# A change to a kernel

A Trainium2 kernel in Tile. Each change is traced through the code before it is run; then its result is given, and at the end why.

## The inputs

From the reference program:

~~~python
D_MODEL = 1024
BATCH = 1
SEQ = 1024
DEPTH = 1
HEAD_DIM = 64
ATTN_WIDTH = D_MODEL // 2
N_ATTN_HEADS = ATTN_WIDTH // HEAD_DIM
REC_WIDTH = D_MODEL - ATTN_WIDTH
REC_BLOCKS = 8
REC_BLOCK = REC_WIDTH // REC_BLOCKS
MIX_WIDTH = ATTN_WIDTH + REC_WIDTH
IN_WIDTH = 3 * ATTN_WIDTH + 2 * REC_WIDTH
REC_CONV = 4
LRU_C = 8.0
D_FF = 3 * D_MODEL
FFN_CONV = 3
WINDOW_DILATIONS = ((128, 1), (512, 4), (2048, 16))
BLOCK = 128
ROPE_THETA = 10000.0
EPS = 1e-6
NEG_INF = -1e30
kernel_name = "hybrid_dilated_attn_rglru_convffn"
_first_inputs = setup_inputs
_narrow_inputs = setup_inputs
~~~

The reference program's inputs, by name, type and shape:

~~~text
x: float32 [1, 1024, 1024]
positions: int32 [1, 1024]
g_mix: float32 [1, 1024]
w_in: float32 [1, 1024, 2560]
q_norm_g: float32 [1, 64]
k_norm_g: float32 [1, 64]
rec_conv_w: float32 [1, 4, 512]
rec_conv_b: float32 [1, 512]
w_rg: float32 [1, 8, 64, 64]
b_rg: float32 [1, 8, 64]
w_ig: float32 [1, 8, 64, 64]
b_ig: float32 [1, 8, 64]
lru_lambda: float32 [1, 512]
g_attn_out: float32 [1, 512]
g_rec_out: float32 [1, 512]
w_out: float32 [1, 1024, 1024]
g_ffn: float32 [1, 1024]
w_up: float32 [1, 1024, 6144]
ffn_conv_w: float32 [1, 3, 6144]
ffn_conv_b: float32 [1, 6144]
w_down: float32 [1, 3072, 1024]
~~~

## The kernel

This version passes the check below. Parts that the changes do not touch are left out, as marked.

~~~python
from contextlib import ExitStack
import concourse.bass as bass
import concourse.tile as tile
from concourse import mybir
from concourse._compat import with_exitstack
F32 = mybir.dt.float32
F32R = mybir.dt.float32r
I32 = mybir.dt.int32
AF = mybir.ActivationFunctionType
OP = mybir.AluOpType
AX = mybir.AxisListType
PSUM = bass.MemoryType.PSUM
P = 128
S = 1024
D = 1024
NK = D // P
NT = S // P
H = 8
HD = 64
W = 512
DFF = 3072
NF = DFF // P
EPS = 1e-6
MAGIC = 12582912.0
# ... lines 25 to 28 left out
PI = 3.1415925
E1 = 2.718281828459045
V_GMIX, V_GFFN, V_GATT, V_GREC = 0, 8, 16, 20
V_RCW, V_RCB, V_BRG, V_BIG, V_LAM = 24, 40, 44, 48, 52
V_FCW, V_FCB = 56, 200
NVEC = 248
NW2 = 10
NRAW = 3
C_ID, C_ONE = 0, 128
C_MASK, C_MID, C_SEL, C_BLK, C_FREQ = 256, 768, 896, 1024, 1028
NCST = 1088
@with_exitstack
def layer_kernel(ctx, tc, xN, xB, xP, pos, vec, qkg, cst, w_in, w_rg, w_ig, w_out, w_up, w_down, out):
    nc = tc.nc
    V, A, G, T = nc.vector, nc.scalar, nc.gpsimd, nc.tensor
    def pool(name, side="left", space=bass.MemoryType.SB):
        st = ctx.enter_context(ExitStack())
        p = st.enter_context(tc.tile_pool(name=name, bufs=1, space=space, side=side, reuse_waits="tile"))
        return p, st
# ... lines 48 to 50 left out
    py, py_close = pool("py")
    dr = ctx.enter_context(tc.tile_pool(name="dr", bufs=1, space=bass.MemoryType.DRAM))
    edge, _ = pool("edge", "right")
    edge.tile([P, 120], F32, name="edge")
# ... lines 55 to 60 left out
    def big(p, tag, bufs, dt=F32):
        return p.tile([P, S], dt, name=tag, tag=tag, bufs=bufs)
    nw2 = [0]
    attn = [False]
    def w2():
        nw2[0] += 1
        second = nw2[0] % NW2 >= NW2 - 2 and not attn[0]
        t = pw.tile([P, 2, W], F32R, name="w2", tag="w2b" if second else "w2", bufs=2 if second else NW2 - 2)
        return t[:, 0, :], t[:, 1, :]
    def stg():
        return py.tile([P, 2, W], F32R, name="stg", tag="stg", bufs=2)
    def mm(name="mm"):
        return cur[0].tile([P, S], F32, name=name, tag="mm", bufs=nmm[0])
    def sm(name="sm"):
        return cur[0].tile([P, W], F32, name=name, tag="sm", bufs=2)
    def cols(n, name, bufs=2):
        return sp.tile([P, n], F32, name=name, tag=name, bufs=bufs)
    def load_piece(src):
        raw = pw.tile([P, W], F32, name="raw", tag="raw", bufs=NRAW)
        nc.sync.dma_start(out=raw, in_=src)
        return raw
    def split_piece(raw, get=None, eng=None):
        hi, lo = get or w2()
        A.activation(hi, raw, AF.Copy)
        (eng or V).tensor_tensor(lo, raw, hi.bitcast(F32), op=OP.subtract)
        return hi, lo
    def mm3(dst, wh, wl, xh, xl, first, last):
        T.matmul(dst, wh, xh, start=first, stop=False)
        T.matmul(dst, wh, xl, start=False, stop=False)
        T.matmul(dst, wl, xh, start=False, stop=last)
    CH = [slice(0, 512), slice(512, 1024)]
    def blocked(x):
        return x.rearrange("p (q r i) -> p q r i", r=4, i=32)
    def natural(x):
        return x.rearrange("p (q i r) -> p q r i", r=4, i=32)
    consts = cp.tile([P, 2 * P], F32, name="consts")
    tabs_ = py.tile([P, NCST - 2 * P], F32, name="tabs")
    vecs = cp.tile([P, NVEC], F32, name="vecs")
    qkgs = cp.tile([P, 2 * HD], F32, name="qkgs")
    posi = cp.tile([P, NT], I32, name="posi")
# ... lines 101 to 107 left out
    def vc(base, i):
        return vecs[:, base + i:base + i + 1]
    mh = cp.tile([P, 1], F32, name="mh")
    V.memset(mh, -0.5)
    warm = cp.tile([P, 1], F32, name="warm")
    A.activation(warm, mh, AF.Tanh)
    nc.sync.dma_start(out=vecs, in_=vec)
    def win_src(k, g):
        return w_in[k * P:(k + 1) * P, g * W:(g + 1) * W]
# ... lines 117 to 144 left out
    def rstd_cols(src, n, scale, name, bufs=2):
        ms = cols(n, name + "_m", bufs)
        V.tensor_scalar(ms, src, scale, EPS, op0=OP.mult, op1=OP.add)
        r = cols(n, name, bufs)
        G.tensor_tensor(r, ms, mh.to_broadcast([P, n]), op=OP.pow)
        return r
    def stat_cols(s2, p=None):
        p = sm("stat") if p is None else p
        for t in range(NT):
            T.matmul(p[:, t:t + 1], s2[:, t * P:(t + 1) * P], ones[:, 0:1], start=True, stop=True)
        return p
    def dg_tile(dt=F32):
        return py.tile([P, W], dt, name="dg", tag="dg", bufs=2)
    def rows_of(r, dst):
        for c in range(2):
            p = sm("rows")
            dg = dg_tile()
            V.tensor_tensor(dg.rearrange("p (t j) -> p t j", j=P), ident.unsqueeze(1).to_broadcast([P, 4, P]),
                            r[:, c * 4:(c + 1) * 4].unsqueeze(2).to_broadcast([P, 4, P]), op=OP.mult)
            T.matmul(p, ones, dg, start=True, stop=True)
            A.activation(dst[:, CH[c]], p, AF.Copy)
# ... lines 166 to 192 left out
    def proj_f(w, f, name):
        p = mm(name)
        for k in range(NK):
            for c in range(2):
                mm3(p[:, CH[c]], w[k][0][:, f * P:(f + 1) * P], w[k][1][:, f * P:(f + 1) * P],
                    xh[k][:, CH[c]], xl[k][:, CH[c]], k == 0, k == NK - 1)
        return p
# ... lines 200 to 229 left out
            def gb(o):
                return gs[:, o:o + 32].unsqueeze(1).to_broadcast([P, NT, 32])
# ... lines 232 to 238 left out
    for i, wsrc in enumerate((w_rg, w_ig)):
        gw = pw.tile([P, 4, P], F32, name="raw", tag="raw", bufs=NRAW)
# ... lines 241 to 257 left out
    base = cp.tile([P, 1], F32, name="base")
# ... lines 259 to 281 left out
    def rec_evac(f, p):
        xs[f] = big(pa, "xr", 4)
        if f == 0:
            y = big(pr, "cv", 5)
            A.activation(y, p, AF.Copy)
            p = y
        V.tensor_tensor(natural(xs[f]), blocked(p), blocked(rB), op=OP.mult)
    def rec_conv(f):
        x, y = xs[f], big(pr, "cv", 5)
        A.activation(y, x, AF.Identity, bias=vc(V_RCB, f), scale=vc(V_RCW, 3 * 4 + f))
        for j in (1, 2, 3):
            V.scalar_tensor_tensor(y[:, j:], x[:, 0:S - j], vc(V_RCW, (3 - j) * 4 + f), y[:, j:],
                                   op0=OP.mult, op1=OP.add)
        hi, lo = big(pr, "cv", 5, F32R), big(pr, "cv", 5, F32R)
        A.activation(hi, y, AF.Copy)
        V.tensor_tensor(lo, y, hi.bitcast(F32), op=OP.subtract)
        xc[f] = (y, hi, lo)
# ... lines 299 to 318 left out
    def rec_scan(f):
        t, ti, e = late[f]
        A.activation(e, e, AF.Sqrt, scale=-1.0)
        V.tensor_tensor(ti, ti, e, op=OP.mult)
        V.tensor_tensor_scan(e, t, ti, 0.0, op0=OP.mult, op1=OP.add)
        A.activation(gl[f], gl[f], AF.Gelu_apprx_tanh)
        G.tensor_tensor(gl[f], gl[f], e, op=OP.mult)
    def gr_evac(f, p):
        g = big(py, "gl", 4)
        V.tensor_tensor(natural(g), blocked(p), blocked(rB), op=OP.mult)
        gl[f] = g
# ... lines 330 to 342 left out
    def pieces(g):
        return [split_piece(load_piece(win_src(k, g)), eng=G if g == 1 and k % 2 else None) for k in range(NK)]
    def proj_t(w, tp, name):
        p = mm(name)
        for k in range(NK):
            for j in range(2):
                ts = slice((2 * tp + j) * P, (2 * tp + j + 1) * P)
                o = p[:, CH[j]]
                T.matmul(o, xh[k][:, ts], w[k][0], start=k == 0, stop=False)
                T.matmul(o, xl[k][:, ts], w[k][0], start=False, stop=False)
                T.matmul(o, xh[k][:, ts], w[k][1], start=False, stop=k == NK - 1)
        return p
    def qk_norm_rope(p, tp, tab, last=False):
        y, sq = big(pa, "xr", 4), big(pa, "ga", 4)
        for j in range(2):
# ... lines 358 to 365 left out
        for j in range(2):
# ... lines 367 to 372 left out
            V.tensor_tensor(yj, yj, ta[:, t:t + 1, :].to_broadcast([P, H, HD]), op=OP.mult)
        (V if last else G).tensor_tensor(y, y, sq, op=OP.add)
        return y
    stores = {n: [dr.tile([P, 2, S], F32R, name=f"{n}{f}") for f in range(4)] for n in "kq"}
    def to_feature(ys, half, name, get=None, bank=None, before=None):
        for f in range(4):
            if before:
                before(f)
            p = (bank or sm)("tr")
            for j in range(4):
                T.transpose(p[:, j * P:(j + 1) * P], ys[j // 2][:, (j % 2) * W + f * P:(j % 2) * W + (f + 1) * P], ident)
            st = (get or stg)()
            A.activation(st[:, 0, :], p, AF.Copy)
            V.tensor_tensor(st[:, 1, :], p, st[:, 0, :].bitcast(F32), op=OP.subtract)
            nc.scalar.dma_start(out=stores[name][f][:, :, CH[half]].bitcast(F32), in_=st.bitcast(F32))
    vs = [None] * NT
    def v_evac(p, t):
        v = big(pr, "cv" if t < 5 else "lt", 5 if t < 5 else 3, F32R).rearrange("p (h d) -> p h d", d=P)
        r = rcol[:, t:t + 1]
        pv_ = p.rearrange("p (h d) -> p h d", d=HD)
        A.activation(v[:, :, 0:HD], pv_, AF.Copy, scale=r)
        V.scalar_tensor_tensor(v[:, :, HD:P], pv_, r, v[:, :, 0:HD].bitcast(F32), op0=OP.mult, op1=OP.subtract)
        vs[t] = v
# ... lines 396 to 443 left out
    def split_big(src, hi, lo, g=None, eng=None):
        if g is None:
            A.activation(hi, src, AF.Copy)
            (eng or V).tensor_tensor(lo, src, hi.bitcast(F32), op=OP.subtract)
        else:
            A.activation(hi, src, AF.Copy, scale=g)
            V.scalar_tensor_tensor(lo, src, g, hi.bitcast(F32), op0=OP.mult, op1=OP.subtract)
    mixr = []
    x2d = [dr.tile([P, S], F32, name=f"x2d{t}") for t in range(NT)]
    def wo_src(f, c):
        return w_out[f * P:(f + 1) * P, c * W:(c + 1) * W]
    def wo_tile():
        return pb.tile([P, W], F32, name="wo", tag="wo", bufs=1)
    st3 = {}
    def stacks(h):
        f, r = h // 2, slice((h % 2) * 64, (h % 2 + 1) * 64)
        if h < 2:
            st3[h] = [big(pk, "xa", 16, F32R) if h else big(pq, "se", 3, F32R) for _ in range(3)]
            G.memset(st3[h][2][64:128, :].bitcast(F32), 0.0)
        qs, kd, kl = st3[h % 2]
        nc.gpsimd.dma_start(out=kd[0:64, :], in_=stores["k"][f][r, 0, :])
        nc.gpsimd.dma_start(out=kd[64:128, :], in_=stores["k"][f][r, 0, :])
        nc.gpsimd.dma_start(out=kl[0:64, :], in_=stores["k"][f][r, 1, :])
        nc.gpsimd.dma_start(out=qs[0:64, :], in_=stores["q"][f][r, 0, :])
        nc.gpsimd.dma_start(out=qs[64:128, :], in_=stores["q"][f][r, 1, :])
        return qs, kd, kl
    def tp_tile():
        return pb.tile([P, W], F32, name="t", tag="t", bufs=3)
    def swap_in(src):
        x = cols(16, "sx", 3)
        V.tensor_tensor(x.rearrange("p (c b) -> p c b", b=4), src.unsqueeze(2).to_broadcast([P, 4, 4]),
                        blk.unsqueeze(1).to_broadcast([P, 4, 4]), op=OP.mult)
        return x
    def swap_mm(x):
        p = tp_tile()
        T.matmul(p[:, 0:16], sel, x, start=True, stop=True)
        return p
    def swap_out(p):
        y = cols(16, "sy", 3)
        V.tensor_tensor(y.rearrange("p (c b) -> p c b", b=4), p[:, 0:16].rearrange("p (c b) -> p c b", b=4),
                        blk.unsqueeze(2).to_broadcast([P, 4, 4]), op=OP.mult)
        d = cols(4, "sd", 6)
        V.tensor_reduce(out=d, in_=y.rearrange("p (c b) -> p b c", b=4), axis=AX.X, op=OP.add)
        return d
    K0 = [0, 0, 0, 0, 3, 4, 4, 4]
    UNITS = [None, (0, 1), (2,), (3,), (4, 5), (6,), (7,)]
    GROUPS = [[(q, 0) for q in range(4)], [(q, 1) for q in range(1, 4)], [(2, 2), (3, 2), (3, 3), (4, 3)],
# ... lines 491 to 493 left out
    def head_start(h):
        if h % 2 == 0:
            ls[h // 2] = cols(16, "l")
        qm = pw.tile([P, W], F32R, name="qm", tag="raw", bufs=NRAW)
        (A.copy if h < 3 else G.tensor_copy)(qm.rearrange("p (r q i) -> p q r i", r=4, i=32), blocked(sts[h][0][:, CH[1]]))
        hd[h] = {"loc": {}, "nm": cols(8, "nm", 3), "nmm": cols(4, "nmm", 3), "lm": cols(4, "lm", 3), "qm": qm}
    def score(h, u):
        d = hd[h]
        qs, kd, kl = sts[h]
        p = pb.tile([P, W], F32, name="s", tag="s", bufs=2)
# ... lines 504 to 518 left out
    def mask_min(h, u):
        d = hd[h]
        p = d.pop(("s", u))
        x = pq.tile([P, W], F32, name="p", tag="pmid" if u == 0 else "p", bufs=2 if u == 0 else 6)
# ... lines 523 to 536 left out
    def all_min(h, u):
        if u >= 4:
            d = hd[h]
            q0, q1 = UNITS[u][0], UNITS[u][-1] + 1
            V.tensor_tensor(d["nm"][:, q0:q1], d["nm"][:, q0:q1], d["nmb"][:, q0 - 4:q1 - 4], op=OP.min)
    def row_exp(h, u):
        d = hd[h]
        for qb in UNITS[u]:
            x, c0, n = d["loc"][qb]
            i = qb * 2 + h % 2
            A.activation(x[:, c0:c0 + n], x[:, c0:c0 + n], AF.Exp, bias=d["nm"][:, qb:qb + 1], scale=-1.0,
                         accum_out=ls[h // 2][:, i:i + 1])
    def mid_exp(h, r):
        d = hd[h]
        c = slice(r * P, (r + 1) * P)
        A.activation(d["pm"][:, c], d["pm"][:, c], AF.Exp, bias=d["nmc"][:, r:r + 1], scale=-1.0,
                     accum_out=d["lm"][:, r:r + 1])
    def turn(h, g):
        d = hd[h]
        p = tp_tile()
        for n, (q, k) in enumerate(GROUPS[g]):
            x, c0 = (d["pm"], k * P) if q is None else (d["loc"][q][0], d["loc"][q][1] + (k - K0[q]) * P)
            T.transpose(p[:, n * P:(n + 1) * P], x[:, c0:c0 + P], ident)
        d["t", g] = p
    def p_hi(h, g):
        d, n = hd[h], len(GROUPS[g]) * P
        d["x", g] = w2()
        A.activation(d["x", g][0][:, 0:n], d["t", g][:, 0:n], AF.Copy)
    def p_lo(h, g):
        d, n = hd[h], len(GROUPS[g]) * P
        hi, lo = d["x", g]
        V.tensor_tensor(lo[:, 0:n], d.pop(("t", g))[:, 0:n], hi[:, 0:n].bitcast(F32), op=OP.subtract)
    def p_v(h, g):
        d = hd[h]
        def pv(k, g, a, n, c0, first=False, last=False):
            for m in range(2):
                T.matmul(d["o"][:, c0:c0 + n], vs[k][:, h, :], d["x", g][m][:, a:a + n],
                         start=first and m == 0, stop=last and m == 1)
        if g in (0, 3):
            d["o"] = pb.tile([P, W], F32, name="o", tag="o", bufs=2)
# ... lines 577 to 580 left out
        elif g == 2:
            pv(2, 2, 0, 256, 256)
            pv(3, 2, 256, 128, 384, last=True)
        elif g == 3:
            pv(4, 3, 0, 512, 0, first=True)
# ... lines 586 to 596 left out
    def out_copy(h):
        t = pw.tile([P, W], F32, name="ot", tag="raw", bufs=NRAW)
        A.activation(t[0:64, :], hd[h]["o"][64:128, :], AF.Copy)
        hd[h]["ot"] = (hd[h]["o"], t)
    def out_add(h, c):
        f, i = h // 2, h % 2
        o, t = hd[h].pop("ot")
        if i == 0 and c == 0:
            af[f] = big(pk, "xa", 16)
        V.tensor_tensor(natural(af[f][i * 64:(i + 1) * 64, CH[c]]), blocked(o[0:64, :]), blocked(t[0:64, :]), op=OP.add)
    def swap_l(h):
        lb = swap_out(hd[h]["x3"])
        l4 = ls[h // 2].rearrange("p (q i) -> p i q", i=2)[:, h % 2, 4:8]
        V.tensor_tensor(l4, l4, lb, op=OP.add)
    lbs = {}
    def inv_l(f, cs=range(2)):
        if cs[0] == 0:
            lbs["r"] = cols(16, "rl")
            V.reciprocal(lbs["r"], ls[f])
        rl = lbs["r"]
        for c in cs:
            lbs[c] = dg_tile()
            V.tensor_copy(lbs[c].rearrange("p (a d) -> p a d", d=HD), rl[:, c * 8:(c + 1) * 8].unsqueeze(2).to_broadcast([P, 8, HD]))
    def inv_turn(c):
        p = tp_tile()
        for j in range(4):
            T.transpose(p[:, j * P:(j + 1) * P], lbs[c][:, j * P:(j + 1) * P], ident)
        lbs[c] = p
    def inv_mul(f, c):
        a = natural(af[f][:, CH[c]])
        V.tensor_tensor(a, a, blocked(lbs.pop(c)), op=OP.mult)
    def inv_sq(f, c):
        if f == 0:
            if c == 0:
                s2a.append(big(pk, "xa", 16))
            A.activation(s2a[0][:, CH[c]], af[f][:, CH[c]], AF.Square)
        else:
            sq = dg_tile()
            A.activation(sq, af[f][:, CH[c]], AF.Square)
            G.tensor_tensor(s2a[0][:, CH[c]], s2a[0][:, CH[c]], sq, op=OP.add)
    def mix_r(f):
        mixr.append((big(pk, "xa", 16, F32R), big(pk, "xa", 16, F32R)))
        A.activation(mixr[f][0], gl[f], AF.Copy)
    def mix_r_lo(f):
        V.tensor_tensor(mixr[f][1], gl[f], mixr[f][0].bitcast(F32), op=OP.subtract)
    def mix_a(f):
        n = 2 * f
        t = [big(pr, "cv" if n + m < 5 else "lt", 5 if n + m < 5 else 3, F32R) for m in range(2)]
        mixa.append(t)
        split_big(af[f], *t, g=vc(V_GATT, f))
    fl = {}
    fw, fraw = {}, {}
    def fill_weights(c, f):
        fraw[c, f] = load_piece(wo_src(4 + f, c))
    def fill_weights2(c, f):
        t = pw.tile([P, 2, W], F32, name="wr", tag="w2", bufs=NW2 - 2)
        for i in range(2):
            nc.sync.dma_start(out=t[:, i, :], in_=wo_src(4 + f + i, c))
            fraw[c, f + i] = t[:, i, :]
    def fill_split(c, f):
        t = big(py, "gl", 4, F32R)
        fw[f] = split_piece(fraw.pop((c, f)), (t[:, 0:W], t[:, W:2 * W]))
    def fill_load(n):
        c, t = divmod(n, NT)
        fl[n] = pq.tile([P, W], F32, name="xf", tag="xf", bufs=2)
        nc.sync.dma_start(out=fl[n], in_=xN[t * P:(t + 1) * P, CH[c]])
    def fill_mm(n, part):
        t = n % NT
        if part == 0:
            fl["p", n] = wo_tile() if n < 14 else pb.tile([P, W], F32, name="wf", tag="s", bufs=2)
        for i in range(4 * part, 4 * part + 4):
            f, m = divmod(i, 3)
            x, w = ((0, 0), (1, 0), (0, 1))[m]
            T.matmul(fl["p", n], mixr[f][x][:, t * P:(t + 1) * P], fw[f][w], start=i == 0, stop=i == 11)
    def fill_add(n):
        c, t = divmod(n, NT)
        x = fl.pop(n)
        V.tensor_tensor(x, x, fl.pop(("p", n)), op=OP.add)
        nc.sync.dma_start(out=x2d[t][:, CH[c]], in_=x)
    fo, wa = {}, {}
    def wa_load(f, c):
        wa[f, c] = load_piece(wo_src(f, c))
    def wa_split(f, c):
        t = pw.tile([P, 2, W], F32R, name="wa", tag="w2b", bufs=2) if (f, c) in ((2, 1), (3, 1)) else None
        wa[f, c] = split_piece(wa[f, c], t is not None and (t[:, 0, :], t[:, 1, :]))
    def wo_mm(p, t, f, c):
        w = wa[f, c]
        ts = slice(t * P, (t + 1) * P)
        for m, (x, k) in enumerate(((0, 0), (1, 0), (0, 1))):
            T.matmul(p, mixa[f][x][:, ts], w[k], start=f == 0 and m == 0, stop=f == 3 and m == 2)
    def first_mm(i, f, c):
        if (i, c) not in fo:
            fo[i, c] = pb.tile([P, W], F32, name="wa", tag=("s", "o" if c else "wo")[i == 0], bufs=2 if i or c else 1)
        wo_mm(fo[i, c], 4 * i, f, c)
    v4 = []
    def v_stream():
        ps4 = [tp_tile(), wo_tile()] + [pb.tile([P, W], F32, name="o", tag="o", bufs=2) for _ in range(2)]
        ps4 = [ps4[i] for i in (0, 2, 3, 1)]
        for k in range(NK):
            for j in (1, 2, 3, 0):
                ts = slice((4 + j) * P, (5 + j) * P)
                for n, (x, w) in enumerate(((xh[k], wv[k][0]), (xl[k], wv[k][0]), (xh[k], wv[k][1]))):
                    T.matmul(ps4[j], x[:, ts], w, start=k == 0 and n == 0, stop=k == NK - 1 and n == 2)
                    yield
        v4.extend(ps4)
    def run(gen, n):
        for _ in range(n):
            if next(gen, 0) == 0:
                break
    yv = []
    def y_load(r):
        y = stg() if r < 2 else pw.tile([P, 2, W], F32R, name="yv", tag="w2b", bufs=2)
        y = y.rearrange("p a w -> p (a w)")
        for k in range(4):
            nc.gpsimd.dma_start(out=y[32 * k:32 * (k + 1), :], in_=vs[k][32 * r:32 * (r + 1)].rearrange("p h d -> p (h d)"))
        yv.append(y.rearrange("p (h d) -> p h d", d=P))
    NS, V0, VN = 7, 51, 5
    ENG = {mybir.EngineType.PE, mybir.EngineType.DVE, mybir.EngineType.Activation, mybir.EngineType.Pool}
# ... lines 715 to 720 left out
    pq.tile([P, W], F32, name="p", tag="p", bufs=6)
    pq.tile([P, W], F32, name="p", tag="pmid", bufs=2)
    with tc.manual_schedule(engines=ENG):
# ... lines 724 to 867 left out
        R = H - 1
# ... lines 869 to 912 left out
    HK, AR = NK // 2, 8
    B11, B21, B22, T1, T2, T3, T4 = range(7)
    px, _ = pool("px")
    th = {i: [px.tile([P, HK, W], F32R, name=f"t{n}{i}", tag=f"{i}{n}") for n in "hl"] for i in (B11, B21, T2, T1, T3, B22)}
    pt, pt_close = pool("pt")
    raw1 = pt.tile([P, HK, W], F32, name="raw1")
    raw2 = pt.tile([P, HK, W], F32, name="raw2")
    def xh_tile(name):
        return pt.tile([P, S], F32, name=name, tag=name, bufs=2)
    def col(t):
        return slice(t % HK * P, (t % HK + 1) * P)
    def wo_in(n):
        xi.append(xh_tile("x2"))
        nc.sync.dma_start(out=xi[n], in_=x2d[ORDER[n]])
    def x2_sum(n):
        t, x, h = ORDER[n], xi[n], xh_tile("h2")
        for c in range(2):
            V.scalar_tensor_tensor(x[:, CH[c]], po[n][c], ra[:, t:t + 1], x[:, CH[c]], op0=OP.mult, op1=OP.add)
        ss = cols(1, "ssf")
        A.activation(h, x, AF.Square, accum_out=ss)
        nc.scalar.dma_start(out=out[t * P:(t + 1) * P, :], in_=x)
        hs.append((h, ss))
    def x2_norm(n):
        h, ss = hs[n]
        rf = rstd_cols(ss, 1, 1.0 / D, "rf")
        A.activation(h, xi[n], AF.Copy, scale=rf)
        if n + 2 < NT:
            wo_in(n + 2)
    def put(i, src, t):
        hi, lo = (x[:, :, col(t)] for x in th[i])
        A.activation(hi, src, AF.Copy)
        V.tensor_tensor(lo, src, hi.bitcast(F32), op=OP.subtract)
    def piece(name):
        return pw.tile([P, W], F32, name=name, tag="raw", bufs=NRAW).rearrange("p (k s) -> p k s", k=HK)
    def turn_token(n):
        trs[n] = []
        for half in range(2):
            p = bank("tr", "z" if n != 5 else "yx"[half])
            for k in range(HK):
                T.transpose(p[:, k * P:(k + 1) * P], hs[n][0][:, (half * HK + k) * P:(half * HK + k + 1) * P], ident)
            trs[n].append(p.rearrange("p (k s) -> p k s", k=HK))
    def blocks(n):
        t = ORDER[n]
        r1, r2 = raw1[:, :, col(t)], raw2[:, :, col(t)]
        new = (r1, r2) if t < HK else (piece("b12"), piece("b22"))
        for half, b in enumerate(new):
            g = vecs[:, V_GFFN + half * HK:V_GFFN + (half + 1) * HK].unsqueeze(2).to_broadcast([P, HK, P])
            V.tensor_tensor(b, trs[n][half], g, op=OP.mult)
        if t < HK:
            src[n] = [(B11, r1), (B21, r2)]
            return
        b12, b22 = new
        V.tensor_tensor(r1, b12, r1, op=OP.subtract)
        t2 = piece("t2")
        V.tensor_tensor(t2, b22, r1, op=OP.subtract)
        t3 = pt.tile([P, W], F32, name="t3", tag="bt").rearrange("p (k s) -> p k s", k=HK)
        V.tensor_tensor(t3, b22, b12, op=OP.subtract)
        V.tensor_tensor(r2, r2, t2, op=OP.subtract)
        src[n] = [(T1, r1), (T2, t2), (T3, t3), (B22, b22)]
    def factors(n):
        for i, b in src[n]:
            put(i, b, ORDER[n])
    xi, hs, po, trs, src = [], [], [[fo[i, 0], fo[i, 1]] for i in range(2)], {}, {}
    ORDER = (0, 4, 1, 5, 2, 6, 3, 7)
    for n in range(2):
        wo_in(n)
    ENGP = {mybir.EngineType.PE, mybir.EngineType.DVE}
    with tc.manual_schedule(engines=ENGP):
        for n in range(2):
            x2_sum(n)
        for n in range(2):
            x2_norm(n)
    psb_close.close()
    ps, ps_close = pool("psC", space=PSUM)
    def bank(name, tag="z"):
        return ps.tile([P, W], F32, name=name, tag=tag, bufs=2 if tag == "z" else 3)
    for tag in "yzx":
        bank(tag, tag)
    g_d = [dr.tile([P, S], F32, name=f"g{ft}") for ft in range(NF)]
    P1, P2, P3, P4, P5, P6, P7 = range(1, 8)
    RIGHT = {P1: B11, P2: B21, P3: B22, P4: T4, P5: T1, P6: T2, P7: T3}
    AHEAD = 3
    aw, ws, acc, us, pm = {}, {}, {}, {}, []
    def ar_tile(name):
        return pm[0].tile([P, W], F32, name=name, tag="ar", bufs=AR)
    def load_w(i, n):
        c, up = n % 2, n // 2
        a = pw.tile([P, W], F32, name="aw", tag="raw", bufs=NRAW) if up and i else ar_tile("aw")
        nc.sync.dma_start(out=a, in_=w_up[up * NF + i, :, CH[c]])
        return a
    def sums(i):
        a = aw.setdefault(i, [])
        a.extend(load_w(i, j) for j in range(len(a), 4))
        a11, a12, a21, a22 = a
        s1 = ar_tile("s1")
        G.tensor_tensor(s1, a21, a22, op=OP.add)
        G.tensor_tensor(a21, a11, a21, op=OP.subtract)
        V.tensor_tensor(a11, s1, a11, op=OP.subtract)
        V.tensor_tensor(a12, a12, a11, op=OP.subtract)
        aw[i] = {P6: a11, P3: a12, P7: a21, P4: a22, P5: s1}
    def left_factor(i, n):
        a = aw.setdefault(i, [])
        if n in (P1, P2):
            if i < AHEAD:
                r = pt.tile([P, W], F32, name="ap", tag="ap", bufs=2)
                nc.sync.dma_start(out=r, in_=w_up[i, :, CH[n == P2]])
                ws[i, n] = split_piece(r)
                return
            a.append(load_w(i, len(a)))
        if n == P5 and i:
            sums(i)
        ws[i, n] = split_piece(a[-1] if n in (P1, P2) else aw[i][n])
    def product(i, n):
        b = {P1: "y", P6: "y", P7: "y", P4: "y", P2: "x", P5: "z", P3: "z"}[n]
        first = n in (P1, P2, P5)
        if first:
            acc[i, b] = bank(b, b)
        wh, wl = ws.pop((i, n))
        xh_, xl_ = th[RIGHT[n]]
        for k in range(HK):
            q = slice(k * P, (k + 1) * P)
            for m, (w, x) in enumerate(((wh, xh_), (wh, xl_), (wl, xh_))):
                T.matmul(acc[i, b], w[:, q], x[:, k, :], start=first and k == 0 and m == 0,
                         stop=k == HK - 1 and m == 2, skip_group_check=not first)
    def wo_token(n):
        po.append([bank("wo", b) for b in ("yy", "yx", "xx")[(n - 2) % 3]])
        for f in range(4):
            for c in range(2):
                wo_mm(po[n][c], ORDER[n], f, c)
    SEQ = """W2 R0 E0 X2 O0 Y2 W3 R1 E1 X3 O1 Y3 W4 R2 E2 X4 O2 Y4 W5 R3 E3 X5 O3 Y5 W6 R4 E4 X6 O4 Y6 L0 L1 W7 R5 X7
        R6 E6 O6 Y7 M0 M1 E5 O5 L2 L3 R7 E7 M2 M3 L4 L5 S0 F0 O7 F1 M4 M5"""
    step = {"W": wo_token, "X": x2_sum, "Y": x2_norm, "R": turn_token, "E": blocks, "O": factors, "S": sums,
            "F": lambda n: left_factor(0, (P5, P6)[n]), "L": lambda n: left_factor(n // 2, (P1, P2)[n % 2]),
            "M": lambda n: product(n // 2, (P1, P2)[n % 2])}
    with tc.manual_schedule(engines=ENGP):
        for x in SEQ.split():
            step[x[0]](int(x[1]))
            if x == "W7":
                pr_close.close()
                pm_, _ = pool("pm", "right")
                pm.append(pm_)
                ar_tile("aw")
                th[T4] = [pm_.tile([P, HK, W], F32R, name=f"t{m}6", tag=f"{T4}{m}") for m in "hl"]
        for t in range(HK, NT):
            put(T4, raw2[:, :, col(t)], t)
    pt_close.close()
    pu, _ = pool("pu", "right")
    def u_tile():
        return pu.tile([P, S], F32, name="u", tag="u", bufs=4)
    def after(i, n):
        y, x, z = (acc.get((i, b)) for b in "yxz")
        if n == P1:
            us[i] = [u_tile()]
        if n == P7:
            us[i].append(u_tile())
        u1, u2 = (us[i] + [None])[:2]
        if n == P1:
            A.activation(u1[:, CH[0]], y, AF.Copy)
        if n == P2:
            V.tensor_tensor(u1[:, CH[0]], u1[:, CH[0]], x, op=OP.add)
        if n == P6:
            A.activation(u1[:, CH[1]], y, AF.Copy)
        if n == P7:
            A.activation(u2[:, CH[1]], y, AF.Copy)
            V.tensor_tensor(u2[:, CH[1]], u2[:, CH[1]], z, op=OP.add)
        if n == P4:
            A.activation(u2[:, CH[0]], y, AF.Copy)
        if n == P3:
            V.tensor_tensor(u1[:, CH[1]], u1[:, CH[1]], z, op=OP.add)
    def conv_start(u, ft):
        y = pu.tile([P, S], F32, name="yg", tag="yg", bufs=2) if ft < NF else pu.tile([P, S], F32, name="yu", tag="yu")
        A.activation(y, u, AF.Identity, bias=vc(V_FCB, ft), scale=vc(V_FCW, 2 * 48 + ft))
        return y
    def conv_step(y, u, ft, j):
        V.scalar_tensor_tensor(y[:, j:], u[:, 0:S - j], vc(V_FCW, (2 - j) * 48 + ft), y[:, j:],
                               op0=OP.mult, op1=OP.add)
    def gated_parts(i):
        u1, u2 = us.pop(i)
        yu, yg = conv_start(u2, NF + i), conv_start(u1, i)
        for y, u, ft in ((yu, u2, NF + i), (yg, u1, i)):
            for j in (1, 2):
                yield 1
                conv_step(y, u, ft, j)
        yield 1
        gate(i, yu, yg)
        yield 0
    def gated(i):
        u1, u2 = us.pop(i)
        y = []
        for u, ft in ((u2, NF + i), (u1, i)):
            y.append(conv_start(u, ft))
            for j in (1, 2):
                conv_step(y[-1], u, ft, j)
        gate(i, *y)
    def gate(i, yu, yg):
        A.activation(yg, yg, AF.Gelu_apprx_tanh)
        G.tensor_tensor(yg, yg, yu, op=OP.mult)
        nc.gpsimd.dma_start(out=g_d[i], in_=yg)
    def step_up(i, n):
        if i < NF:
            if (i, n) not in ws:
                left_factor(i, n)
            product(i, n)
            after(i, n)
    KP = 3
    DORDER = (P2, P1, P6, P5, P7, P3, P4)
    NQ = 7 * NF // (2 * KP)
    pairs, held, lf, dn = {}, {}, {}, {}
    slots = {i: [(px, f"{i}{m}") for m in "hl"] for i in th}
    slots[T4] = [(pm[0], f"{T4}{m}") for m in "hl"]
    free = slots[B11] + slots[B21][0:1] + slots[T2] + slots[T3][0:1] + slots[T4][1:2] + slots[B22]
    ring = slots[B21][1:2] + slots[T1]
    sums_at, nring = [], [0]
    def in_slot(s, shape, name, dt=F32):
        return s[0].tile(shape, dt, name=name, tag=s[1])
    def chunk(c):
        return range(c * KP, min((c + 1) * KP, NF // 2))
    def pair_load(c, m):
        for j in chunk(c):
            held[j, m] = free.pop(0)
            t = in_slot(held[j, m], [P, 2, S], "blk")
            nc.sync.dma_start(out=t[:, 0, :], in_=g_d[2 * j + m])
            nc.sync.dma_start(out=t[:, 1, :], in_=w_down[(2 * j + m) * P:(2 * j + m + 1) * P, :])
            for i, x in enumerate("gw"):
                for h in range(2):
                    pairs.setdefault(j, {})[x, m, h] = t[:, i, CH[h]]
    def pair_free(c, m):
        free.extend(held.pop((j, m)) for j in chunk(c))
    def units(q):
        r = (0, 1)[q % 2] if q < 7 else (2, 1, 0)[q % 3]
        if r == 0:
            return w2(), w2()
        if r == 1:
            t = in_slot(ring[nring[0] % 3], [P, 4, W], "fx", F32R)
            nring[0] += 1
            return (t[:, 0, :], t[:, 1, :]), (t[:, 2, :], t[:, 3, :])
        fs = []
        for _ in range(2):
            k = next(PU)
            t = pu.tile([P, S], F32R, name="fx", tag=k, bufs=BUFS[k])
            fs.append((t[:, CH[0]], t[:, CH[1]]))
        return fs
    def down_sums(j, n):
        d = pairs[j]
        a11, a21, a12, a22 = (d.get(("g", m, c)) for m in range(2) for c in range(2))
        b11, b12, b21, b22 = (d.get(("w", m, c)) for m in range(2) for c in range(2))
        if n == P6 and not sums_at:
            for k in (slots[T3][1], slots[T4][0]):
                t = in_slot(k, [P, 4, W], "st")
                sums_at.extend(t[:, i, :] for i in range(4))
        if n in (P6, P5, P3, P4):
            s2, t2 = sums_at[j % KP * 2:j % KP * 2 + 2]
        def diff(o, x, y, op=OP.subtract):
            V.tensor_tensor(o, x, y, op=op)
            return o
        if n == P2:
            return a12, b21
        if n == P1:
            return a11, b11
        if n == P6:
            diff(a21, a11, a21)
            diff(s2, a22, a21)
            diff(b11, b12, b11)
            return s2, diff(t2, b22, b11)
        if n == P5:
            return diff(a11, a11, s2, OP.add), b11
        if n == P7:
            return a21, diff(b12, b22, b12)
        if n == P3:
            return diff(a12, a12, s2), b22
        return a22, diff(b21, b21, t2)
    def down_factors(q, j):
        if q < NQ:
            j += q // 7 * KP
            l, r = down_sums(j, DORDER[q % 7])
            ul, ur = units(q)
            lf[q, j] = split_piece(l, ul), split_piece(r, ur)
    def early_factors():
        raws = []
        for j in range(KP):
            l, r = ar_tile("l"), ar_tile("r")
            nc.sync.dma_start(out=l, in_=g_d[2 * j + 1][:, CH[0]])
            nc.sync.dma_start(out=r, in_=w_down[(2 * j + 1) * P:(2 * j + 2) * P, CH[0]])
            raws.append((l, r))
        for j, (l, r) in enumerate(raws):
            lf[0, j] = split_piece(l), split_piece(r)
    def down_bank(q, i):
        b = "x" if DORDER[q % 7] in (P2, P5, P3) else "y"
        if (b, i) not in dn:
            dn[b, i] = bank("dn", b if i < 3 else "z")
        return dn[b, i]
    def down_mm(q, i):
        p, first, c = down_bank(q, i), DORDER[q % 7] in (P2, P1, P5), q // 7 * KP
        for j in range(c, c + KP):
            l, r = lf[q, j]
            for m, (x, w) in enumerate(((0, 0), (1, 0), (0, 1))):
                T.matmul(p, l[x][:, i * P:(i + 1) * P], r[w], start=first and j == c and m == 0,
                         stop=j == c + KP - 1 and m == 2, skip_group_check=not first)
    def down_out(q, i):
        h, c = {P2: (0, 0), P1: (0, 0), P6: (0, 1), P5: (1, 1), P7: (1, 1), P3: (0, 1), P4: (1, 0)}[DORDER[q % 7]]
        t = h * HK + i
        e = ar_tile("ev")
        A.activation(e, down_bank(q, i), AF.Copy)
        nc.gpsimd.dma_start(out=out[t * P:(t + 1) * P, CH[c]], in_=e, accum_op=OP.add)
    for i in range(AHEAD):
        after(i, P1)
        after(i, P2)
    last = NF - 1
    for i in range(last):
        for d, n in ((0, P5), (0, P6), (0, P7), (1, P1), (0, P4), (1, P2), (0, P3)):
            if d == 0 or i + 1 >= AHEAD:
                step_up(i + d, n)
        gated(i)
    BUFS = {"u": 4, "yg": 2, "yu": 1}
    PU = iter(["u", "u", "u", "u", "yg", "yg", "yu"] * 8)
    for n in (P5, P6, P7):
        left_factor(last, n)
    early_factors()
    for n in (P4, P3):
        left_factor(last, n)
    pair_load(0, 0)
    LATE, end = {(3, 3), (4, 1), (4, 3), (5, 1), (5, 3), (6, 1)}, gated_parts(last)
    with tc.manual_schedule(engines=ENGP | {mybir.EngineType.Activation}):
        product(last, P5)
        for i, n in enumerate((P6, P7, P4, P3)):
            product(last, n)
            if n != P3:
                after(last, n)
            if n == P4:
                pair_load(0, 1)
            for x in (((1, 0),), ((1, 1), (1, 2)), ((2, 0),), ((2, 1),))[i]:
                down_factors(*x)
            down_mm(0, i)
        after(last, P3)
        for q in range(1, NQ):
            if q % 7 == 3:
                pair_load(q // 7 + 1, 1)
            if q % 7 == 4:
                pair_free(q // 7, 0)
                pair_load(q // 7 + 1, 0)
            if q % 7 == 5:
                pair_free(q // 7, 1)
            for i in range(HK):
                if (q, i) in LATE:
                    next(end)
                down_mm(q, i)
                down_out(q, i)
                if q == 1:
                    down_out(0, i)
                    down_factors(*((2, 2) if i == 0 else (3, i - 1)))
                elif i < KP:
                    down_factors(q + 2, i)
def _consts():
    import numpy as np
    c = np.zeros((P, NCST), np.float32)
    s = np.arange(S)
    tok = s // P * P + s % 32 * 4 + s % P // 32
    def logc(delta):
        cnt = ((delta >= 0) & (delta <= 128)).astype(np.int64)
        cnt += (delta >= 0) & (delta <= 512) & (delta % 4 == 0)
        cnt += (delta >= 0) & (delta <= 2048) & (delta % 16 == 0)
        return np.where(cnt > 0, -np.log(np.maximum(cnt, 1)), 1e30)
    c[:, C_MASK:C_MASK + 4 * P] = logc(tok[384:512, None] - tok[None, 0:512])
    g = np.arange(P)
    mid = logc(512 + 4 * (g[:, None] - g[None, :]))
    mid[0:32, 96:128] = 1e30
    c[:, C_MID:C_MID + P] = mid
    c[:, C_SEL:C_SEL + P] = g[:, None] % 32 == g[None, :] % 32
    c[:, C_BLK:C_BLK + 4] = g[:, None] // 32 == np.arange(4)[None, :]
    c[:, C_ID:C_ID + P] = np.eye(P)
    c[:, C_ONE:C_ONE + P] = 1.0
    c[:, C_FREQ:C_FREQ + 32] = (np.float32(10000.0) ** (-np.arange(32, dtype=np.float32) / np.float32(32)))[None, :]
    return c
def kernel(**inputs):
    import numpy as np
    import concourse.bacc as bacc
    from concourse.bass_utils import run_bass_kernel_spmd
    a = {k: np.asarray(v) for k, v in inputs.items()}
    def col(v):
        v = v.reshape(-1, P)
        return np.ascontiguousarray(v.T)
    vec = np.concatenate([
        col(a["g_mix"][0]), col(a["g_ffn"][0]), col(a["g_attn_out"][0]), col(a["g_rec_out"][0]),
        col(a["rec_conv_w"][0]), col(a["rec_conv_b"][0]), col(a["b_rg"][0]), col(a["b_ig"][0]),
        col(a["lru_lambda"][0]), col(a["ffn_conv_w"][0]), col(a["ffn_conv_b"][0])], axis=1)
    qkg = np.broadcast_to(np.concatenate([a["q_norm_g"][0], a["k_norm_g"][0]])[None, :], (P, 2 * HD))
    ins = {
        "xN": a["x"][0],
        "xB": a["x"][0].reshape(NT, 32, 4, D).transpose(0, 2, 1, 3).reshape(S, D),
        "xP": a["x"][0].T.reshape(D, NT, 32, 4).transpose(0, 1, 3, 2).reshape(D, S),
        "pos": a["positions"][0].reshape(NT, 32, 4).transpose(0, 2, 1).reshape(NT, P).T,
        "vec": vec,
        "qkg": qkg,
        "cst": _consts(),
        "w_in": a["w_in"][0],
        "w_rg": a["w_rg"][0],
        "w_ig": a["w_ig"][0],
        "w_out": a["w_out"][0],
        "w_up": a["w_up"][0].reshape(8, P, 48, P).transpose(2, 1, 0, 3).reshape(48, P, 1024),
        "w_down": a["w_down"][0],
    }
    ins = {k: np.ascontiguousarray(v) for k, v in ins.items()}
    nc = bacc.Bacc("TRN2", target_bir_lowering=False, num_devices=1, dynamic_dma_scratch_size=4096)
    arrays, args = {}, []
    for k, v in ins.items():
        arrays[f"in_{k}_dram"] = v
        args.append(nc.dram_tensor(f"in_{k}_dram", v.shape, mybir.dt.from_np(v.dtype), kind="ExternalInput").ap())
    args.append(nc.dram_tensor("out_0_dram", (S, D), F32, kind="ExternalOutput").ap())
    with tile.TileContext(nc, schedule_with_timeline_sim=True) as tc:
        layer_kernel(tc, *args)
    r = run_bass_kernel_spmd(nc, [arrays], core_ids=[0])
    return np.ascontiguousarray(r.results[0]["out_0_dram"])[None]
~~~

## The check

Each version is built for the chip and then run in the instruction-level simulator with its race detector on. The run must end, and the outputs must be finite and agree with the reference within bounds. A version can fail by a data race, a semaphore race, a deadlock, NaN or inf, wrong values, a read of memory that it has not written, or a refusal by the build. The simulator fills memory that was never written with NaN and refuses most reads of bytes that still belong to an earlier tile. Tile gives a tile its slot at its first write; tiles of one tag take their slots in the order in which the code first writes them, while other ready work may be reordered; a deadlock over slots is found when the kernel is built. The race detector takes semaphore waits and drains, with what follows from them, as order. Queue order serves between TensorE's matmuls and transposes, except in the row-tile case below; on another engine it does not order a compute instruction's write after an earlier compute instruction's read, whatever the distance. It also counts as data races, when nothing orders them, two engines on one PSUM bank and 32-partition quadrant, reads included; two matmuls from different row tiles of one tiling mode into one bank and quadrant; and two Pool instructions in which different Q7 cores both read or both write the same 16 partitions, the cores being counted from each operand's start partition. A wait on an engine's compute instruction covers its earlier compute instructions. Most reads of SBUF or PSUM bytes last written under another tensor's name are refused, padding included.

## Change 1, to the kernel above

~~~diff
--- before.py
+++ after.py
@@ -1139,7 +1139,7 @@
     def pair_free(c, m):
         free.extend(held.pop((j, m)) for j in chunk(c))
     def units(q):
-        r = (0, 1)[q % 2] if q < 7 else (2, 1, 0)[q % 3]
+        r = (0, 1)[q % 2] if q < 14 else (0, 1, 2)[q % 3]
         if r == 0:
             return w2(), w2()
         if r == 1:
@@ -1231,7 +1231,7 @@
     for n in (P4, P3):
         left_factor(last, n)
     pair_load(0, 0)
-    LATE, end = {(3, 3), (4, 1), (4, 3), (5, 1), (5, 3), (6, 1)}, gated_parts(last)
+    LATE, end = {(8, 3), (9, 3), (10, 1), (10, 3), (11, 1), (12, 3)}, gated_parts(last)
     with tc.manual_schedule(engines=ENGP | {mybir.EngineType.Activation}):
         product(last, P5)
         for i, n in enumerate((P6, P7, P4, P3)):
~~~

### Trace

1. Hunk by hunk.
   - Hunk 1 alters `units(q)`. For q < 14 it now alternates w2 (r = 0) and ring (r = 1). From 14 on it uses `(0, 1, 2)[q % 3]` instead of `(2, 1, 0)[q % 3]`. The tags touched are "w2"/"w2b", the three `ring` slots, and in pool `pu` "u" (4), "yg" (2) and "yu" (1).
   - Hunk 2 moves the six `next(end)` calls of `gated_parts(last)` from (3,3)..(6,1) to (8,3), (9,3), (10,1), (10,3), (11,1), (12,3). It touches the tiles u1, u2, yu and yg of i = 23, and `g_d[23]`.

2. What each `next(end)` runs. The first, at (8,3), runs `conv_start` for yu and yg, then yields. The second to fifth each run one `conv_step`: (9,3) and (10,1) on yu, (10,3) and (11,1) on yg. The sixth, at (12,3), runs `gate`: Gelu on yg on ScalarE, `G.tensor_tensor(yg, yg, yu)`, then `nc.gpsimd.dma_start(out=g_d[i], in_=yg)`. There are six entries for six stages, so the count is right.

3. Is `g_d[23]` written before its read? NQ = 7*24/6 = 28. Row 23 is j = 11, m = 1, in chunk 3. `pair_load(q // 7 + 1, 1)` gives chunk 3 at q = 17. The gate at q = 12 comes first in the code, so the DRAM dependency is an ordinary read after write. This closes.

4. Does alternation for q = 7..13 overfill the ring or w2? At step 5, `down_factors(7, 0)` asks for the ring slot of `lf[5, 0]`, still read by `down_mm(5, 1)` to `down_mm(5, 3)`. Those TensorE instructions use factors already split and banks whose `down_out` calls precede them on ScalarE, so they can finish and let the split go on. Step 3 with units(5) has the same shape, and its TensorE work likewise waits on nothing later. For w2, units(8) follows units(6) with six tiles each; the six of q = 6 are read by `down_mm(6, ·)`, which again needs no later ScalarE instruction. No cycle here.

5. When are the pu slots first taken over? `PU` is consumed only for r = 2. For q < 14 r is never 2; 14 % 3 = 2 gives r = 2. So units(14) is the first, called by `down_factors(q + 2, i)` at q = 12, with i = 0, 1, 2. In each trip `next(end)`, `down_mm` and `down_out` come before it.
   - i = 0 takes "u", "u".
   - i = 1 takes "u", "u".
   - i = 2 takes "yg", "yg".

6. Are the "u" slots free? Four "u" tiles are the last before: u1, u2 of i = 22 and of i = 23. Those of 22 ended with `gated(22)`. Those of 23 are last read by the conv step at (11,1), before q = 12. The four reuses follow all readers, so these close.

7. Are the "yg" slots free at q = 12, i = 2? The last two tiles are yg(22) and yg(23). yg(22) ends with the DMA to `g_d[22]`, emitted earlier on the GpSimd queue, so one fx tile gets its slot. The other needs the slot of yg(23), allocated at (8,3), whose Gelu, multiply and store lie in `gate` at (12,3): i = 3, after `down_factors(14, 2)` at i = 2.

8. Could the scheduler bring the gate forward? The block is `tc.manual_schedule(engines=ENGP | {mybir.EngineType.Activation})`, so ScalarE keeps code order. The second fx tile is `ur`; its first write is `A.activation(hi, raw, AF.Copy)` in `split_piece(r, ur)`. It waits until yg(23) is released, which needs `A.activation(yg, yg, AF.Gelu_apprx_tanh)`. That Gelu stands behind the copy on the same engine; the Trainium skill's PSUM page says ScalarE's queue is strict FIFO. The copy waits for the Gelu and the Gelu for the copy: a cycle, whichever of the two yg slots is handed out first.

9. The old code for comparison: its first r = 2 was q = 9, called at step 7, after the gate at (6,1). The new boundary 14 is called from step 12, while the gate is one trip too late in that step. "yu" would come next, at units(17) in step 15, after the gate; no second fault there.

10. Weighing. The DRAM read, "u" reuse, ring and w2 close. The "yg" reuse does not: it is a slot cycle on every schedule, because ScalarE's order is fixed, and it is met when the kernel is built, before any run. The forecast is a deadlock over the yg slot.

Verdict before the run: it deadlocks (chance of passing: 3 in 100).

### Result

The version deadlocked.

~~~text
DeadlockException: Deadlock detected!
Tile blk_9359 (needed by I-9360, InstDMACopy from kernel.py::1134) is waiting for a slot of tag '0h' of pool 'px' (bufs=1); all of that tag's slots are held by blk_8860.
Tile blk_9362 (needed by I-9363, InstDMACopy from kernel.py::1134) is waiting for a slot of tag '0l' of pool 'px' (bufs=1); all of that tag's slots are held by blk_8863.
Tile blk_9365 (needed by I-9366, InstDMACopy from kernel.py::1134) is waiting for a slot of tag '1h' of pool 'px' (bufs=1); all of that tag's slots are held by blk_8866.
Tile fx_8985 (needed by I-8988, InstActivation from kernel.py::84) is waiting for a slot of tag 'yg' of pool 'pu' (bufs=2); all of that tag's slots are held by fx_8984, yg_8699.
If the tiles on a line above must be live at the same time, raise bufs= for their tag or give some of them another tag.
  line 1321, in kernel: with tile.TileContext(nc, schedule_with_timeline_sim=True) as tc:
~~~

## Trying a fix

Step 8 found this cycle: fx_8985 is the second "yg" factor of q = 14, i = 2; fx_8984 and yg_8699 (row 23) hold both slots. The three blk lines are chunk 3 loads queued behind it. The sixth `LATE` entry must precede that trip.

~~~diff
--- before.py
+++ after.py
@@ -1232,5 +1232,5 @@
         left_factor(last, n)
     pair_load(0, 0)
-    LATE, end = {(8, 3), (9, 3), (10, 1), (10, 3), (11, 1), (12, 3)}, gated_parts(last)
+    LATE, end = {(8, 3), (9, 3), (10, 1), (10, 3), (11, 1), (11, 3)}, gated_parts(last)
     with tc.manual_schedule(engines=ENGP | {mybir.EngineType.Activation}):
         product(last, P5)
~~~

At (11, 3) the Gelu follows the last conv step at (11, 1) and precedes every `units(14)` copy on ScalarE, so yg(23) is released without later ScalarE work. Six entries still serve six stages, and `g_d[23]` is stored before the loads at q = 17. The 0h, 0l and 1h slots then free up as the chunk 2 splits proceed. The remaining risk is a later slot cycle, but "yu", ring and w2 reuse recount cleanly. Chance of passing: 92 in 100.

The patched version passed the check.

The pass confirms that the "yg" cycle was the only fault the check met in this version; the patched version was not run on a chip. The patch cures the order and keeps the new `units` line and five of the six `LATE` entries. It gives up the gate's place in trip 12. The try's sentence that the sixth entry must precede the trip q = 12, i = 2 is too strict: `next(end)` comes first within a trip, so an entry at (12, 1), or even at (12, 2), would by the code's order also precede `down_factors(14, 2)`, but no run tested either.

## Why change 1 failed

The deciding rule is slot exhaustion on a queue with fixed order: a tile's first write must not stand ahead, on one engine, of work that the release of its slot waits for. Here that work is the Gelu, which the multiply and the store that release yg(23) follow. The message shows the exhausted tag; ScalarE's place in `tc.manual_schedule` gives the order. Before the change the first r = 2 was q = 9, asked for in trip 7, after the gate at (6, 1).

On a chip. The build stops while the instructions are being ordered, so no program exists and nothing reaches a chip.

The trace in hindsight. The forecast was right. Steps 7 and 8 decided it and hold: the second "yg" tile at i = 2 precedes the gate at (12, 3).

Recounted from the code: six `next(end)` stages; chunk 3, m = 1 loaded at q = 17; the last four "u" tiles those of 22 and 23; "yu" next at `units(17)` in trip 15.

Step 8 rested on ScalarE keeping code order inside `tc.manual_schedule`; the result is consistent with it. The patched version's pass bears out step 4, since ring and w2 use is unchanged there.

To carry over. When a change delays work in a manually ordered block or moves the reuse of that work's tile tag, list per trip who takes each slot, and check that nothing that the release of the old tile needs, on whatever engine its last reader runs, has to wait for the first write of the new one.
